# A change to a kernel

A Trainium2 kernel in raw Bass. Each change is traced through the code before it is run; then its result is given, and at the end why.

## The inputs

From the reference program:

~~~python
D_MODEL = 1024
BATCH = 1
SEQ = 128
DEPTH = 1
DEC_BATCH = 1
DEC_SEQ = 512
PAST_LEN = 128
GRID_W = 64
N_BRANCH = 4
BRANCH_WIDTH = D_MODEL // 4
FT_GROUPS = 4
FT_GROUP = BRANCH_WIDTH // FT_GROUPS
RW_HEAD = 64
RW_HEADS = BRANCH_WIDTH // RW_HEAD
RW_LORA_W = 32
RW_LORA_A = 32
RW_LORA_G = 64
RW_GN_EPS = 64e-5
GLA_HEADS = 4
GLA_DV = BRANCH_WIDTH // GLA_HEADS
GLA_DK = GLA_DV // 2
GLA_KEY_WIDTH = GLA_HEADS * GLA_DK
GLA_RANK = 16
GLA_TAU = 16.0
GLA_CHUNK = 64
CONV_W = 3
N_EXPERTS = 64
EXPERT_FF = 256
SHARED_FF = 256
TOP_K = 8
N_GROUPS = 8
TOPK_GROUPS = 4
ROUTED_SCALE = 2.5
MOE_BLOCK = 128
NORM_EPS = 1e-6
IN_SIZES = (BRANCH_WIDTH,
            BRANCH_WIDTH, BRANCH_WIDTH, BRANCH_WIDTH,
            2 * RW_LORA_W, 2 * RW_LORA_A, RW_LORA_G,
            GLA_KEY_WIDTH, GLA_KEY_WIDTH, BRANCH_WIDTH,
            2 * GLA_RANK, BRANCH_WIDTH,
            BRANCH_WIDTH, BRANCH_WIDTH, BRANCH_WIDTH,
            N_BRANCH * D_MODEL)
~~~

The reference program's inputs, by name, type and shape:

~~~text
x_prompt: float32 [1, 128, 1024]
x_sample: float32 [1, 512, 1024]
state_rwkv: float32 [1, 1, 2, 4, 64, 64]
state_gla: float32 [1, 1, 2, 4, 32, 64]
c: float32 [1, 1024]
c_ctx: float32 [1024]
w_mod: float32 [1, 1024, 6144]
b_mod: float32 [1, 6144]
g_norm_mix: float32 [1, 1024]
g_norm_ffn: float32 [1, 1024]
w_in: float32 [1, 1024, 6880]
rw_w0: float32 [1, 2, 256]
rw_w_up: float32 [1, 2, 32, 256]
rw_a0: float32 [1, 2, 256]
rw_a_up: float32 [1, 2, 32, 256]
rw_g_up: float32 [1, 64, 256]
rw_k_k: float32 [1, 256]
rw_k_a: float32 [1, 256]
rw_r_k: float32 [1, 4, 64]
rw_ln_w: float32 [1, 256]
rw_ln_b: float32 [1, 256]
gla_a_up: float32 [1, 2, 16, 128]
gla_a_b: float32 [1, 2, 128]
gla_norm: float32 [1, 256]
conv_w: float32 [1, 3, 256]
w_branch: float32 [1, 4, 256, 1024]
w_out: float32 [1, 1024, 1024]
w_router: float32 [1, 1024, 64]
b_router: float32 [1, 64]
we_gate: float32 [1, 64, 1024, 256]
we_up: float32 [1, 64, 1024, 256]
we_down: float32 [1, 64, 256, 1024]
ws_gate: float32 [1, 1024, 256]
ws_up: float32 [1, 1024, 256]
ws_down: float32 [1, 256, 1024]
g_final: float32 [1024]
~~~

## The kernel

This version passes the check below. Parts that the changes do not touch are left out, as marked.

~~~python
from contextlib import ExitStack
import numpy as np
import concourse.bass as bass
from concourse import mybir
F32, U32, I32 = mybir.dt.float32, mybir.dt.uint32, mybir.dt.int32
ALU = mybir.AluOpType
ACT = mybir.ActivationFunctionType
AX = mybir.AxisListType
P = 128
D = 1024
KD = D // P
T_LAT, T_CTX = 512, 128
T = T_LAT + T_CTX
NT = T // P
# ... lines 15 to 28 left out
(IDENT, HEADS, LT, GT, LE, GE, LEV_F, LEV_B) = (0, 1, 2, 3, 4, 5, 6, 13)
(ONES, GBLK, C_END) = (20, 21, 23)
# ... lines 31 to 36 left out
    def link(self, ins):
        ins.then_inc(self.sem, 1)
        self.k += 1
        self.eng.wait_ge(self.sem, self.base + self.k)
    def laps(self, n, per):
        return _Laps(self, n, per)
class _Laps:
    def __init__(self, chain, n, per):
        self.chain, self.n, self.per = chain, n, per
    def __enter__(self):
        c = self.chain
        self.start = c.k
        self.fori = c.eng.Fori(0, self.n)
# ... lines 50 to 83 left out
def norm_and_project(nc, m):
# ... lines 85 to 87 left out
    with Tools(nc, "norm_and_project") as a:
# ... lines 89 to 116 left out
        with nc.Block() as block:
            @block.sync
            def _(sp):
# ... lines 120 to 127 left out
                sp.dma_start(m.const[:, 0:P], m.constants[:, 0:P]).then_inc(ident_in, 16)
# ... lines 129 to 139 left out
                sp.dma_start(flat(rows[:]), m.b_mod[:, 2 * D:6 * D].to_broadcast([2, 4 * D])).then_inc(rows_in, 16)
                sp.dma_start(g_row[:], m.g_norm_ffn.to_broadcast([2, D])).then_inc(rows_in, 16)
                sp.dma_start(m.const[:, P:], m.constants[:, P:]).then_inc(const_in, 16)
# ... lines 143 to 179 left out
            def _(dve):
# ... lines 181 to 188 left out
                dve.tensor_reduce(sel[:], m.const[:, 0:P].rearrange("p (j g) -> p g j", j=GROUPS)[:, 0:2, :], AX.X, ALU.add
                                  ).then_inc(sel_ok, 1)
                for t in range(NT):
# ... lines 192 to 195 left out
                    ch.link(dve.reciprocal(rstd[:, t:t + 1], rms[:, t:t + 1]))
# ... lines 197 to 204 left out
                over_groups = lambda ap: ap.unsqueeze(2).to_broadcast([P, KD, 2])
# ... lines 206 to 235 left out
            def _(pe):
# ... lines 237 to 271 left out
                for t in range(NT):
# ... lines 273 to 275 left out
                    for k in range(KD):
                        mm = pe.transpose(ps[:, t % 2, k * P:(k + 1) * P], xn[:, t % 2, k::KD], m.const[:, 0:P])
# ... lines 278 to 361 left out
def head_sum(pe, m, ps, src):
    for c in range(2):
        for lo, hi in ((0, 512), (512, T)):
            mm = pe.matmul(ps[:, c, lo:hi], m.const[:, HEADS * P:(HEADS + 1) * P], src[:, c, lo:hi],
                           start=True, stop=True)
    return mm
def project_and_prepare(nc, m, r):
    C0 = -float(np.exp(-0.5))
    KK_AT, ZW, ZA, GATE_AT, BONUS_AT = (10, 0), ((10, 1), (12, 1)), ((11, 0), (13, 0)), (17, 0), (17, 1)
    with Tools(nc, "rwkv_prepare") as a:
# ... lines 372 to 387 left out
        with nc.Block() as block:
# ... lines 389 to 454 left out
            def _(dve):
# ... lines 456 to 463 left out
                ch.link(dve.reciprocal(rec[:], rec[:]))
                ch.link(dve.tensor_mul(kk[:], kk[:], rec[:]))
                for d in range(2):
# ... lines 467 to 471 left out
                    for c in range(2):
                        mid = half[:, c, :].unsqueeze(2).to_broadcast([P, NQ, CHUNK])
# ... lines 474 to 555 left out
def rwkv_scan(nc, m, r):
# ... lines 557 to 563 left out
    with Tools(nc, "rwkv_scan") as a:
# ... lines 565 to 583 left out
        mask = lambda n: masks[:, n, :].unsqueeze(1).to_broadcast([P, 4, C])
        asks = lambda n: masks[:, n, :].bitcast(U32).unsqueeze(1).to_broadcast([P, 4, C])
# ... lines 586 to 593 left out
        with nc.Block() as block:
# ... lines 595 to 612 left out
            def _(pool):
                pool.memset(kept[:], 0.0).then_inc(zeroed, 1)
                pool.wait_ge(masks_in, 16)
                def identity(s):
                    for d in range(2):
                        if s >= 2:
                            pool.wait_ge(U_mm[d], 2 * (s - 1))
                        pool.tensor_copy(XX[d][:, s % 2].rearrange("p k n t -> p (k n) t"),
                                         masks[:, IDENT64, :].unsqueeze(1).to_broadcast([P, 8, C])).then_inc(eye[d], 1)
# ... lines 622 to 634 left out
            def _(pe):
                ident = lambda par: m.const[rows(par), C * par:C * par + C]
# ... lines 637 to 871 left out
            def _(dve):
                def gates(d, n):
                    i = min(chunk(d, n), chunk(d, n + 1))
                    return step[d][:, :, i:i + 1].to_broadcast([P, 2, C])
                def mid(d, n):
                    q = chunk(d, n)
                    return r.mid[d][:, :, q:q + 1].to_broadcast([P, 2, C])
# ... lines 879 to 899 left out
                def grow_state(n, d):
# ... lines 901 to 915 left out
                    elif n + 1 < 2 * NT:
# ... lines 917 to 963 left out
def gla_and_merge(nc, m):
# ... lines 965 to 969 left out
    cs = lambda n: m.const[:, n * P:(n + 1) * P]
# ... lines 971 to 978 left out
    with Tools(nc, "gla_and_merge") as a:
# ... lines 980 to 1006 left out
        wide = ps[:, 4:8, :].rearrange("p (c k) n -> p c (k n)", c=2)
# ... lines 1008 to 1020 left out
        with nc.Block() as block:
            @block.sync
            def _(sp):
# ... lines 1024 to 1031 left out
                def define(r, n):
                    sp.dma_start(unused[:, r:r + n, :], m.const[:, 0:D].unsqueeze(1).to_broadcast([P, n, D])
# ... lines 1034 to 1091 left out
            def _(pe):
# ... lines 1093 to 1151 left out
                for j in range(2 * NF):
                    half_tile(j // 2, j % 2)
                    if j == 0:
                        pe.wait_ge(y_ready, 1)
                        head_sum(pe, m, wide, y).then_inc(y_mm, 1)
                    if j == 1:
                        pe.wait_ge(y_ready, 2)
                        head_sum(pe, m, wide, y2).then_inc(y_mm, 1)
                    if j == 2:
                        pe.wait_ge(up_in, 32)
                        pe.wait_ge(y_ready, 3)
                        for d in range(2):
                            at = slice(GA + 32 * d, GA + 32 * d + 16)
                            for lo, hi in ((0, 512), (512, T)):
                                mm = pe.matmul(wide[:, d, lo:hi], up[at, :], pr[at, GDGA, lo:hi], start=True, stop=True)
                        mm.then_inc(up_mm, 1)
                    if j == 3:
                        pe.wait_ge(x_out, 2)
                        for t in range(NT):
                            for c in range(2):
                                mm = pe.transpose(work[:, (2 * t + c) * P:(2 * t + c + 1) * P],
                                                  pr[:, GV + c, t * P:(t + 1) * P], m.const[:, 0:P])
# ... lines 1174 to 1176 left out
                    if j == TURN_AT:
                        pe.wait_ge(prods, 2)
                        pe.wait_ge(copied, NR)
                        for d in range(2):
                            for t in range(NT):
                                mm = pe.transpose(work[:, (NT * d + t) * P:(NT * d + t + 1) * P],
                                                  kd[:, d, t * P:(t + 1) * P], m.const[:, 0:P])
# ... lines 1184 to 1187 left out
                    if j == NORM_AT:
                        pe.wait_ge(o_ready, 1)
                        head_sum(pe, m, wide, o2).then_inc(o_sum, 1)
            @block.scalar
            def _(act):
# ... lines 1193 to 1222 left out
                for d in range(2):
                    act.activation(x[d], wide[:, d, 0:T], ACT.Identity, bias=m.vec[:, GAB + d:GAB + d + 1]
# ... lines 1225 to 1254 left out
            def _(dve):
                ch = Chain(dve, dve_chain)
                mask = m.const[:, GBLK * P:(GBLK + 2) * P]
# ... lines 1258 to 1264 left out
                def gates(d):
# ... lines 1266 to 1271 left out
                    whole = tiles(b)[:, :, P - 1:P].to_broadcast([P, NT, P])
# ... lines 1273 to 1283 left out
                def start(n):
# ... lines 1285 to 1290 left out
                    dve.tensor_sub(diff[n % BUF].rearrange("p (n w) -> p n w", w=2 * w), c,
                                   c[:, :, at:at + 1].to_broadcast([P, T // (2 * w), 2 * w])).then_inc(from_mid, 1)
# ... lines 1293 to 1307 left out
                def copy(n):
# ... lines 1309 to 1313 left out
                    for d in dirs:
                        hold = asks(cs(IDENT if li is None else (LEV_F, LEV_B)[d] + li).bitcast(U32), n)
                        c = dve.copy_predicated(
                            asks(flat(sc[d][:]), n).rearrange("p (t n) w -> p t n w", t=NT * H),
                            hold.unsqueeze(1).to_broadcast([P, NT * H, HP // w, w]),
# ... lines 1319 to 1338 left out
                ch.link(dve.scalar_tensor_tensor(out=y, in0=wide[:, :, 0:T], scalar=-1.0 / 64, in1=y, op0=ALU.mult,
# ... lines 1340 to 1343 left out
                dve.tensor_scalar(y2, wide[:, :, 0:T], 1.0 / 64, 64e-5, ALU.mult, ALU.add).then_inc(y_ready, 1)
                dve.wait_ge(y_rms, 1)
                ch.link(dve.reciprocal(y2, y2))
# ... lines 1347 to 1359 left out
                for j in range(ROUND_AT, 2 * NF):
# ... lines 1361 to 1388 left out
                    if j == NORM_AT:
                        dve.wait_ge(o_sum, 1)
                        dve.tensor_scalar(o2, wide[:, :, 0:T], 1.0 / 64, EPS, ALU.mult, ALU.add).then_inc(o_ready, 1)
                    if j == NORM_AT + 1:
                        dve.wait_ge(o_rms, 1)
                        ch.link(dve.reciprocal(o2, o2))
# ... lines 1395 to 1401 left out
                        ch.link(dve.tensor_add(to, to, part[:, (NF - 1) % 2, :]))
N_EXP, N_GRP, TOP_K, TOP_G, FF = 64, 8, 8, 4, 256
STRIP, PARTS = 32, T // 32
QUADS = N_EXP // 4
MIN_BLOCKS, MAX_BLOCKS, MAX_ROUNDS = T * TOP_K // P, 174, 44
IDX_BLOCKS = MAX_BLOCKS + 2
LARGE, SMALL = (6, 4, 4, 2), (4, 3, 3, 2)
ROUND_LARGE, ROUND_SMALL = sum(LARGE) // 4, sum(SMALL) // 4
TAB = 8
(V_EXPERT, V_DONE) = (0, 4)
COUNTS = (N_LARGE, N_SMALL, LAP_SMALL, N_LAPS, LAST_LAP, N_ROUNDS) = range(6)
(C_IOTA, C_P, C_TOK, C_REV, C_REV_P, C_LANE, C_LIMIT, C_EVEN, C_TURN, C_J, C_EDGE, C_EDGE_MORE, C_SIZE, C_SIZE_MORE,
 C_TURN_SIZE, C_DONE, C_FIRST, C_FIRST_MORE, C_CAP, C_LAST) = np.cumsum(
    [0, 64, 1, NT, 64, 1, 3, 4 * 64, 8, 3, 4, 3, 3, 3, 3, 3, 4, 64, 64, 64]).tolist()
def group(t):
    return 0 if t == CTX else 1
class Room:
    def __init__(self, *regions):
        self.regions, self.used = regions, [0] * len(regions)
    def take(self, shape, dt=F32):
        n = int(np.prod(shape[1:]))
        at = next(i for i, r in enumerate(self.regions) if self.used[i] + n <= r.shape[1])
        ap = self.regions[at][:, self.used[at]:self.used[at] + n]
        self.used[at] += n
        ap = ap if dt == F32 else ap.bitcast(dt)
        names = "abc"[:len(shape) - 1]
        sizes = dict(zip(names, shape[1:]))
        return ap.rearrange(f"p ({' '.join(names)}) -> p {' '.join(names)}", **sizes)
SLOTS, GU, DN = 4, KD * 2 * FF, 2 * D
SHARED = SLOTS - 1
def place_experts(m):
    gu, dn = m.slots[:, 0:SLOTS * GU], m.slots[:, SLOTS * GU:]
    m.w_gu = gu.rearrange("p (s j c k n) -> p s j c k n", s=SLOTS, j=2, c=2, k=KD // 2)
    m.w_dn = dn.rearrange("p (s k n) -> p s k n", s=SLOTS, k=2)
    free = flat(m.w_out_sb)
    part = lambda at, n: free[:, at:at + n]
    pairs = lambda ap: ap.rearrange("p (b f) -> p b f", b=2)
    m.exp_y, m.exp_xg = pairs(part(0, 2 * D)), pairs(part(2 * D, 2 * D))
    m.exp_xT = part(4 * D, 2 * D).rearrange("p (b k t) -> p b k t", b=2, k=KD)
    m.exp_sg, m.exp_hs, m.exp_hsT = (pairs(part(6 * D + 2 * FF * n, 2 * FF)) for n in range(3))
    m.wide = part(6 * D + 6 * FF, 4 * P).rearrange("p (j e) -> p j e", e=N_EXP)
    beyond = flat(m.proj[:])[:, KD * D + NT * D:]
# ... lines 1444 to 1449 stand in the diff
    m.shared_sg, m.shared_hs, m.shared_hsT = part(0, FF), pairs(part(FF, 2 * FF)), pairs(part(3 * FF, 2 * FF))
    m.list_f = part(5 * FF, 4 * P).rearrange("p (g q j) -> p g q j", g=4, q=4)
    m.list_u = part(5 * FF + 4 * P, P).bitcast(U32)
def output_and_route(nc, m):
    with Tools(nc, "output_and_route") as a:
        w_out = m.w_out_sb
        room = Room(m.slots[:, 0:3 * GU], m.slots[:, SLOTS * GU:SLOTS * GU + 3 * DN])
        w_r = room.take([P, KD, N_EXP])
        mod = room.take([P, 2, 3, D])
        sq = room.take([P, D])
        h2, h2_quarters = room.take([P, 2, D]), room.take([P, 2, D])
        h2T = [m.merged[:, :, t * P:(t + 1) * P] for t in range(NT)]
        ss, rms = room.take([P, NT]), room.take([P, NT])
# ... lines 1463 to 1469 stand in the diff
        idx_u, idx_g, eq_g = room.take([P, 8], U32), room.take([P, 8]), room.take([P, TOP_G, N_GRP])
        e8, idx_e = room.take([P, 8]), m.idx_e
        eq = room.take([P, NT, TOP_K, N_EXP])
        wide = room.take([P, TOP_K, N_EXP])
# ... lines 1474 to 1480 stand in the diff
        over, above = room.take([P, 4, N_EXP]), room.take([P, 4, QUADS])
        limits, even, half = room.take([P, 1]), room.take([P, QUADS // 2]), room.take([P, 1])
        large, rounds, blocks, ends = (room.take([P, QUADS]), room.take([P, QUADS]), room.take([P, QUADS]),
                                       room.take([P, 3, QUADS]))
        past, past_end, quad, start, inside, large3 = (room.take([P, 3, QUADS]), room.take([P, 3, QUADS]), *(
            room.take([P, 3]) for n in range(4)))
        turns, turn, strip, edge, edges = (room.take([P, 2, 3]), room.take([P, 2]), room.take([P, 2, 4]), room.take([P, 2, 3]),
                                           room.take([P, 2, 4, 3]))
        size, size_turn, slot = room.take([P, 2, 3]), room.take([P, 2, 3]), room.take([P, 3, 4])
        rank, found = room.take([P, 3, 4]), room.take([P, 3, 4])
        at_rank = flat(eq)[:, 0:12 * N_EXP].rearrange("p (r e) -> p r e", r=12)
        before_round, done4, scal = room.take([P, 1]), room.take([P, 4]), room.take([P, len(COUNTS)])
        begin, first, of_expert, diag2 = (room.take([P, QUADS]), room.take([P, 4, QUADS]), room.take([P, 2]),
                                          room.take([P, 2, N_EXP]))
        list_row8 = room.take([P, 2, 4])
        tab = room.take([P, TAB], I32)
        ps_mix, ps_t, ps_r = a.ps("ps_mix", [P, D]), a.ps("ps_t2", [P, D]), a.ps("ps_r", [P, 512])
        ps_gu, ps_y = a.ps("ps_gu", [P, 2 * FF]), a.ps("ps_y", [P, D])
        (w_in, r_in, mix_mm, mix_out, sq_ok, ms_ok, rms_ok, h2_ok, h2_store, turned, h2T_ok, r_mm, r_out, gu_mm, sig_ok,
         hs_ok, hs_turned, hsT_ok, y_mm, y_out, m_ok, pos_mm, pos_ok, zeroed, list_zero, addr_ok, scattered, cnt_mm,
         tab_ok, tab_store, tab_in, e_chain, quarters_ok, move_ok, move_mm, row_ok, row_mm) = a.sems(*(f"e_{n}" for n in (
            "w_in", "r_in", "mix_mm", "mix_out", "sq_ok", "ms_ok", "rms_ok", "h2_ok", "h2_store", "turned", "h2T_ok", "r_mm",
            "r_out", "gu_mm", "sig_ok", "hs_ok", "hs_turned", "hsT_ok", "y_mm", "y_out", "m_ok", "pos_mm", "pos_ok",
            "zeroed", "list_zero", "addr_ok", "scattered", "cnt_mm", "tab_ok", "tab_store", "tab_in", "chain",
            "quarters_ok", "move_ok", "move_mm", "row_ok", "row_mm")))
        list_rows, list_in = a.sems("e_list_rows", "e_list_in")
        iota_e, iota_p = rc[:, C_IOTA:C_IOTA + N_EXP], rc[:, C_P:C_P + 1]
        given = lambda at, n: rc[:, at:at + n]
        ident, ones, before = (m.const[:, n * P:(n + 1) * P] for n in (IDENT, ONES, LT))
        row = lambda ap, n: ap.unsqueeze(1).to_broadcast([P, n, ap.shape[1]])
        with nc.Block() as block:
            @block.sync
            def _(sp):
                for i, g in enumerate((0, 1)):
                    for j, r in enumerate((2, 3, 4)):
                        sp.dma_start(mod[:, g, j, :], m.mod_dram[g, r:r + 1, :].to_broadcast([P, D])
                                     ).then_inc(w_in, 16)
                sp.dma_start(w_r[:], m.w_router[0].rearrange("(p k) n -> p k n", k=KD)).then_inc(r_in, 16)
                sp.dma_start(bias[:], m.b_router.to_broadcast([P, N_EXP])).then_inc(r_in, 16)
                sp.dma_start(rc[:], m.route_constants).then_inc(r_in, 16)
                for c, ap in enumerate((m.ws_gate, m.ws_up)):
                    sp.dma_start(m.w_gu[:, SHARED, :, c].rearrange("p j k n -> p j (k n)"),
# ... lines 1523 to 1532 left out
                sp.dma_start(m.table[:], m.tab_dram.rearrange("b c -> (b c)").unsqueeze(0)).then_inc(tab_in, 16)
# ... lines 1534 to 1536 left out
            def _(pool):
# ... lines 1538 to 1548 left out
                def scatter(t):
                    pool.wait_ge(addr_ok, t + 1)
                    for j in range(TOP_K):
# ... lines 1552 to 1562 left out
                pool.wait_ge(scattered, 16 * NT * TOP_K)
# ... lines 1564 to 1643 left out
            def _(act):
# ... lines 1645 to 1665 left out
                for t in range(NT):
# ... lines 1667 to 1671 left out
                    act.activation(score[:, t, :], ps_r[:, 0:N_EXP], ACT.Sigmoid).then_inc(r_out, 1)
# ... lines 1673 to 1678 left out
            def _(dve):
# ... lines 1680 to 1686 left out
                    ch.link(dve.tensor_mul(h2[:, t % 2, :], ps_mix[:], mod[:, g, 0, :]))
                    dve.tensor_add(m.x[:, t, :], m.x[:, t, :], h2[:, t % 2, :]).then_inc(mix_out, 1)
                def norm(t):
                    g = group(t)
                    dve.wait_ge(sq_ok, t + 1)
                    dve.tensor_scalar(ss[:, t:t + 1], ss[:, t:t + 1], 1.0 / D, EPS, ALU.mult, ALU.add
                                      ).then_inc(ms_ok, 1)
                    dve.wait_ge(rms_ok, t + 1)
                    ch.link(dve.reciprocal(rms[:, t:t + 1], rms[:, t:t + 1]))
                    ch.link(dve.scalar_tensor_tensor(out=h2[:, t % 2, :], in0=m.x[:, t, :], scalar=rms[:, t:t + 1],
                                                     in1=mod[:, g, 2, :], op0=ALU.mult, op1=ALU.mult))
                    dve.tensor_add(h2[:, t % 2, :], h2[:, t % 2, :], mod[:, g, 1, :]).then_inc(h2_ok, 1)
                def silu(t):
                    dve.wait_ge(sig_ok, t + 1)
                    if t >= 2:
                        dve.wait_ge(hs_turned, t - 1)
                    ch.link(dve.tensor_mul(hs[:, t % 2, :], sg[:], ps_gu[:, 0:FF]))
                    dve.tensor_mul(hs[:, t % 2, :], hs[:, t % 2, :], ps_gu[:, FF:]).then_inc(hs_ok, 1)
                def choose(t):
                    dve.wait_ge(r_out, t + 1)
                    ch.link(dve.tensor_add(sel[:], score[:, t, :], bias[:]))
                    for g in range(N_GRP):
                        s = dve.max(top[:, g, :], sel[:, g * 8:(g + 1) * 8])
                    ch.link(s)
                    ch.link(dve.tensor_add(gs[:], top[:, :, 0], top[:, :, 1]))
                    ch.link(dve.max(g8[:], gs[:]))
                    ch.link(dve.max_index(idx_u[:], g8[:], gs[:]))
                    ch.link(dve.tensor_copy(idx_g[:], idx_u[:]))
                    ch.link(dve.tensor_tensor(eq_g[:], iota_e[:, 0:N_GRP].unsqueeze(1).to_broadcast([P, TOP_G, N_GRP]),
                                              idx_g[:, 0:TOP_G].unsqueeze(2).to_broadcast([P, TOP_G, N_GRP]),
                                              ALU.is_equal))
                    ch.link(dve.tensor_reduce(gm[:], eq_g[:].rearrange("p j g -> p g j"), AX.X, ALU.add))
                    ch.link(dve.tensor_scalar(pen[:], gm[:], 1.0, 1e30, ALU.subtract, ALU.mult))
                    members = lambda ap: ap.rearrange("p (g e) -> p g e", e=8)
                    of_group = lambda ap: ap.unsqueeze(2).to_broadcast([P, N_GRP, 8])
                    ch.link(dve.tensor_mul(members(selm[:]), members(sel[:]), of_group(gm[:])))
                    ch.link(dve.tensor_add(members(selm[:]), members(selm[:]), of_group(pen[:])))
                    ch.link(dve.max(e8[:], selm[:]))
                    ch.link(dve.max_index(idx_u[:], e8[:], selm[:]))
                    ch.link(dve.tensor_copy(idx_e[:, t, :], idx_u[:]))
                    ch.link(dve.tensor_tensor(eq[:, t], row(iota_e, TOP_K),
                                              idx_e[:, t, :].unsqueeze(2).to_broadcast([P, TOP_K, N_EXP]),
# ... lines 1729 to 1739 stand in the diff
                    dve.wait_ge(pos_ok, t + 1)
                    ch.link(dve.tensor_mul(wide[:], eq[:, t], row(pos_in[:], TOP_K)))
                    ch.link(dve.tensor_reduce(pos8[:, t, :], wide[:], AX.X, ALU.add))
                    ch.link(dve.scalar_tensor_tensor(out=addr[:, t, :], in0=idx_e[:, t, :], scalar=float(T),
                                                     in1=pos8[:, t, :], op0=ALU.mult, op1=ALU.add))
                    dve.tensor_copy(addr_u[:, t, :], addr[:, t, :]).then_inc(addr_ok, 1)
                dve.wait_ge(w_in, 16 * 6)
                residual(0)
                norm(0)
                dve.wait_ge(r_in, 16 * 6)
                ch.link(dve.tensor_copy(tok_u[:], rc[:, C_TOK:C_TOK + NT]))
                residual(1)
                norm(1)
                for t in range(NT):
                    if t + 2 < NT:
                        residual(t + 2)
                    if t >= 1:
                        places(t - 1)
                    if t + 2 < NT:
                        norm(t + 2)
                    elif t + 2 == NT:
                        silu(0)
                    choose(t)
                places(NT - 1)
                silu(1)
                dve.wait_ge(cnt_mm, 1)
                ch.link(dve.tensor_copy(cnt[:], ps_r[:, 0:N_EXP]))
                ch.link(dve.scalar_tensor_tensor(out=key[:], in0=cnt[:], scalar=float(N_EXP), in1=given(C_REV, N_EXP),
                                                 op0=ALU.mult, op1=ALU.add))
                ch.link(dve.tensor_mul(tmp[:], cnt[:], ident[:, 0:N_EXP]))
                ch.link(dve.tensor_reduce(cnt_p[:], tmp[:], AX.X, ALU.add))
                ch.link(dve.scalar_tensor_tensor(out=key_p[:], in0=cnt_p[:], scalar=float(N_EXP), in1=given(C_REV_P, 1),
                                                 op0=ALU.mult, op1=ALU.add))
                ch.link(dve.tensor_scalar(hit[:], key[:], key_p[:], None, ALU.is_gt))
                ch.link(dve.tensor_reduce(rank_p[:], hit[:], AX.X, ALU.add))
                ch.link(dve.tensor_scalar(hit[:], iota_e, rank_p[:], None, ALU.is_equal))
                ch.link(dve.tensor_scalar(moved[:, 0, :], hit[:], cnt_p[:], None, ALU.mult))
                dve.tensor_scalar(moved[:, 1, :], hit[:], iota_p, None, ALU.mult).then_inc(move_ok, 1)
                dve.wait_ge(move_mm, 1)
                ch.link(dve.tensor_copy(flat(by_rank), ps_r[:, 0:2 * N_EXP]))
                by = lambda ap, *shape: ap.to_broadcast([P, *shape])
                ch.link(dve.tensor_tensor(over[:], by(by_rank[:, 0:1, :], 4, N_EXP),
                                          given(C_LIMIT, 4 * N_EXP).rearrange("p (r e) -> p r e", r=4), ALU.is_gt))
                ch.link(dve.tensor_reduce(above[:], over[:].rearrange("p r (j g) -> p r g j", j=4), AX.X, ALU.max))
                ch.link(dve.tensor_reduce(limits[:], above[:, 0, :], AX.X, ALU.add))
                ch.link(dve.tensor_scalar(even[:], given(C_EVEN, QUADS // 2), limits[:], None, ALU.is_lt))
                ch.link(dve.tensor_reduce(half[:], even[:], AX.X, ALU.add))
                ch.link(dve.tensor_scalar(half[:], half[:], 1.0, None, ALU.max))
                ch.link(dve.tensor_scalar(large[:], given(C_IOTA, QUADS), 0.5, half[:], ALU.mult, ALU.is_lt))
                ch.link(dve.tensor_reduce(rounds[:], above[:, 1:4, :].rearrange("p r g -> p g r"), AX.X, ALU.add))
# ... lines 1790 to 1792 left out
                for lane, of in enumerate((blocks, blocks, rounds)):
                    ch.link(dve.tensor_tensor_scan(ends[:, lane, :], ones[:, 0:QUADS], of[:], 0.0, ALU.mult, ALU.add))
                ch.link(dve.tensor_tensor(past[:], ends[:], by(given(C_LANE, 3).unsqueeze(2), 3, QUADS), ALU.is_le))
                ch.link(dve.tensor_reduce(quad[:], past[:], AX.X, ALU.add))
                ch.link(dve.tensor_mul(past_end[:], past[:], ends[:]))
                ch.link(dve.tensor_reduce(start[:], past_end[:], AX.X, ALU.max))
                ch.link(dve.tensor_sub(inside[:], given(C_LANE, 3), start[:]))
                ch.link(dve.tensor_scalar(large3[:], quad[:], 0.5, half[:], ALU.mult, ALU.is_lt))
                ch.link(dve.tensor_tensor(turns[:], by(inside[:, 0:2].unsqueeze(2), 2, 3),
                                          by(given(C_TURN, 3).unsqueeze(1), 2, 3), ALU.is_ge))
                ch.link(dve.tensor_reduce(turn[:], turns[:], AX.X, ALU.add))
                ch.link(dve.scalar_tensor_tensor(out=inside[:, 0:2], in0=turn[:], scalar=-float(ROUND_LARGE), in1=inside[:, 0:2],
                                                 op0=ALU.mult, op1=ALU.add))
                ch.link(dve.scalar_tensor_tensor(out=strip[:], in0=by(inside[:, 0:2].unsqueeze(2), 2, 4), scalar=4.0,
                                                 in1=by(given(C_J, 4).unsqueeze(1), 2, 4), op0=ALU.mult, op1=ALU.add))
                wider = by(large3[:, 0:2].unsqueeze(2), 2, 3)
                ch.link(dve.tensor_mul(edge[:], wider, by(given(C_EDGE_MORE, 3).unsqueeze(1), 2, 3)))
                ch.link(dve.tensor_add(edge[:], edge[:], by(given(C_EDGE, 3).unsqueeze(1), 2, 3)))
                ch.link(dve.tensor_tensor(edges[:], by(strip[:].unsqueeze(3), 2, 4, 3), by(edge[:].unsqueeze(2), 2, 4, 3),
                                          ALU.is_ge))
                ch.link(dve.tensor_reduce(slot[:, 0:2, :], edges[:], AX.X, ALU.add))
                ch.link(dve.tensor_copy(slot[:, 2, :], given(C_J, 4)))
                ch.link(dve.scalar_tensor_tensor(out=rank[:], in0=slot[:], scalar=float(QUADS), in1=by(quad[:].unsqueeze(2), 3, 4),
                                                 op0=ALU.mult, op1=ALU.add))
                ch.link(dve.tensor_tensor(at_rank[:], row(iota_e, 12), by(flat(rank).unsqueeze(2), 12, N_EXP), ALU.is_equal))
                ch.link(dve.tensor_mul(at_rank[:], at_rank[:], row(by_rank[:, 1, :], 12)))
                ch.link(dve.tensor_reduce(flat(found), at_rank[:], AX.X, ALU.add))
                ch.link(dve.tensor_mul(size[:], wider, by(given(C_SIZE_MORE, 3).unsqueeze(1), 2, 3)))
                ch.link(dve.tensor_add(size[:], size[:], by(given(C_SIZE, 3).unsqueeze(1), 2, 3)))
                ch.link(dve.tensor_mul(size_turn[:], by(turn[:].unsqueeze(2), 2, 3), by(given(C_TURN_SIZE, 3).unsqueeze(1), 2, 3)))
                ch.link(dve.tensor_sub(size[:], size_turn[:], size[:]))
                ch.link(dve.tensor_mul(edges[:], edges[:], by(size[:].unsqueeze(2), 2, 4, 3)))
                ch.link(dve.tensor_reduce(list_row8[:], edges[:], AX.X, ALU.add))
                ch.link(dve.tensor_add(list_row8[:], list_row8[:], strip[:]))
                ch.link(dve.scalar_tensor_tensor(out=list_row8[:], in0=by(turn[:].unsqueeze(2), 2, 4), scalar=float(LARGE[0]),
# ... lines 1828 to 1833 left out
                ch.link(dve.tensor_reduce(before_round[:], past[:, 2, :], AX.X, ALU.max))
# ... lines 1835 to 1854 left out
                ch.link(dve.tensor_mul(first[:], by(large[:].unsqueeze(1), 4, QUADS), by_slot(C_FIRST_MORE)))
                ch.link(dve.tensor_add(first[:], first[:], by_slot(C_FIRST)))
                ch.link(dve.scalar_tensor_tensor(out=first[:], in0=by(begin[:].unsqueeze(1), 4, QUADS), scalar=4.0, in1=first[:],
                                                 op0=ALU.mult, op1=ALU.add))
                for n, of in enumerate((flat(first), given(C_CAP, N_EXP))):
                    ch.link(dve.tensor_mul(tmp[:], of, hit[:]))
                    ch.link(dve.tensor_reduce(of_expert[:, n:n + 1], tmp[:], AX.X, ALU.add))
# ... lines 1862 to 1868 left out
                ch.link(dve.tensor_copy(m.iota_e, iota_e))
# ... lines 1870 to 1872 left out
                ch.link(dve.tensor_copy(m.list_f, m.list_u.rearrange("p (g j) -> p g j", g=4).unsqueeze(2).to_broadcast(
                    [P, 4, 4, P // 4])))
def combine(a, m, ps, rows_ready):
    RING, ON_PE, LAPS = TOP_K, 5, 2
    room = Room(m.slots)
# ... lines 1878 to 1887 left out
    def on_sync(sp):
        for g in range(2):
            sp.dma_start(gate[:, g, :], m.mod_dram[g, 5:6, :].to_broadcast([P, D])).then_inc(vec_in, 16)
        sp.dma_start(gf[:], m.g_final.unsqueeze(0).to_broadcast([P, D])).then_inc(vec_in, 16)
# ... lines 1892 to 1898 left out
    def on_gpsimd(pool):
        rows_ready(pool)
        for n in range(NT * TOP_K):
            t, j = n // TOP_K, order[n % TOP_K]
            if t >= LAPS and j < ON_PE:
                pool.wait_ge(used, (t - LAPS) * ON_PE + j + 1)
            elif t >= LAPS:
                pool.wait_ge(added, (t - LAPS) * (TOP_K - ON_PE) + j - ON_PE + 1)
# ... lines 1907 to 1927 left out
    def on_vector(dve):
        rows_ready(dve)
        ch = Chain(dve, chain)
        def diagonals(t):
            dve.tensor_mul(diag[:, t % 2], m.const[:, 0:P].unsqueeze(1).to_broadcast([P, ON_PE, P]),
                           m.weight[:, t, 0:ON_PE].unsqueeze(2).to_broadcast([P, ON_PE, P])).then_inc(diag_ok, 1)
# ... lines 1934 to 1936 left out
        for t in range(NT):
            acc = m.acc[:, t, :]
            for j in range(ON_PE, TOP_K):
                dve.wait_ge(got[t % LAPS][j], 16 * (t // LAPS + 1))
                dve.scalar_tensor_tensor(out=acc, in0=rows[:, t % LAPS, j, :], scalar=m.weight[:, t, j:j + 1],
                                         in1=acc, op0=ALU.mult, op1=ALU.add).then_inc(added, 1)
                dve.wait_ge(added, t * (TOP_K - ON_PE) + j - ON_PE + 1)
# ... lines 1944 to 1954 left out
            ch.link(dve.reciprocal(rms[:, t:t + 1], rms[:, t:t + 1]))
# ... lines 1956 to 1960 left out
def experts(nc, m):
    Q = 4
    with Tools(nc, "experts") as a:
# ... lines 1964 to 1978 left out
        ident = m.const[:, 0:P]
        pool_done, list_turn, list_ok = a.sems("b_pool_done", "b_list_turn", "b_list_ok")
        list2_in, list2_ok, list2_turn, y_chain = a.sems("b_list2_in", "b_list2_ok", "b_list2_turn", "b_y_chain")
        pos8, at_row, at_cap, turns3 = m.pos8, *(a.sb(n, [P, NT, TOP_K]) for n in ("at_row", "at_cap", "turns3"))
# ... lines 1983 to 1985 left out
        def entry(eng, row, c, low, top):
            return eng.value_load(m.table[0:1, bass.ds(TAB * row + c, 1)], min_val=low, max_val=top)
# ... lines 1988 to 1994 left out
        with nc.Block() as block:
            @block.sync
            def _(sp):
                total = laps(sp)
                of = lambda ap, e: ap[0][bass.ds(e, 1)]
# ... lines 2000 to 2003 left out
                def load_gu(e, s):
                    for c, ap in enumerate((m.we_gate, m.we_up)):
                        sp.dma_start(w_gu[:, s, :, c].rearrange("p j k n -> p j (k n)"),
                                     of(ap, e).rearrange("a (p j k) n -> p (a j) (k n)", j=2, k=KD // 2)
                                     ).then_inc(gu_in[s], 16)
                def load_dn(e, s):
                    down = of(m.we_down, e).rearrange("a (k p) n -> k p (a n)", p=P)
# ... lines 2011 to 2038 left out
                with sp.Fori(2, n) as v:
# ... lines 2040 to 2050 left out
            def _(pool):
# ... lines 2052 to 2086 left out
                with pool.Fori(2, n) as i:
# ... lines 2088 to 2099 left out
            def _(pe):
# ... lines 2101 to 2181 left out
                with pe.Fori(0, n_large) as i:
                    rounds(LARGE, 1, 2 * i, i)
                with pe.Fori(0, n_small) as i:
# ... lines 2185 to 2187 left out
            def _(act):
# ... lines 2189 to 2192 left out
                def copy_y(b, i):
                    act.wait_ge(y_mm, 4 * i + 2 * b + 2)
                    act.wait_ge(y_store[b], 16 * i)
                    act.activation(y[:, b, 512:D], ps_y[:, 512:D], ACT.Copy).then_inc(y_half_ok[1][b], 1)
# ... lines 2197 to 2199 left out
                def lap(i):
                    gate(0, i)
                    copy_y(1, i - 1)
                    copy_hs(0, i)
                    gate(1, i)
                    copy_y(0, i)
# ... lines 2206 to 2223 left out
                gate(1, 0)
                copy_y(0, 0)
                copy_hs(1, 0)
                lap(1)
                with act.Fori(2, n) as i:
                    lap(i)
                copy_y(1, last_lap(act))
                sum_scalar(act)
            @block.vector
            def _(dve):
                n = laps(dve)
                dve.wait_ge(list_turn, 1)
                dve.tensor_scalar(idx_all[:, 0:P, :].rearrange("p r g -> p g r"),
                                  ps_gu[:, 0, :].rearrange("p (g r) -> p g r", g=Q),
                                  float(Q), m.vec[:, QUAD:QUAD + 1], ALU.mult, ALU.add).then_inc(list_ok, 1)
                def turn_x(b, i):
                    dve.wait_ge(gathered[b], 16 * Q * i + 16 * Q)
                    dve.wait_ge(gu_mm, 2 * i + b - 1)
                    dve.transpose(xT[:, b].rearrange("p k (g j) -> p k g j", g=Q),
                                  xg[:, b, :].rearrange("p (g k i) -> p k g i", g=Q, k=KD)).then_inc(xT_ok[b], 1)
                def swish(b, i):
                    dve.wait_ge(sig_ok[b], i + 1)
                    dve.wait_ge(hs_turned[b], i)
                    dve.tensor_mul(hs[:, b, :], sg[:, b, :], ps_gu[:, b, 0:FF]).then_inc(mul_ok[b], 1)
                    dve.wait_ge(mul_ok[b], i + 1)
                    dve.tensor_mul(hs[:, b, :], hs[:, b, :], ps_gu[:, b, FF:]).then_inc(hs_ok[b], 1)
                def copy_y(b, i):
                    dve.wait_ge(y_mm, 4 * i + 2 * b + 1)
                    dve.wait_ge(y_store[b], 16 * i)
                    dve.tensor_copy(y[:, b, 0:512], ps_y[:, 0:512]).then_inc(y_half_ok[0][b], 1)
                def lap(i):
                    swish(0, i)
                    copy_y(1, i - 1)
                    turn_x(0, i + 1)
                    swish(1, i)
                    copy_y(0, i)
                    turn_x(1, i + 1)
                ch = Chain(dve, y_chain)
                row = lambda ap: ap.unsqueeze(1).to_broadcast([P, TOP_K, N_EXP])
                def rows_of(t):
                    ch.link(dve.tensor_tensor(m.wide, row(m.iota_e), m.idx_e[:, t, :].unsqueeze(2).to_broadcast(
                        [P, TOP_K, N_EXP]), ALU.is_equal))
# ... lines 2266 to 2271 stand in the diff
                    for r in (2, 3):
                        ch.link(dve.scalar_tensor_tensor(out=m.product[:, 0:NT, 0:TOP_K], in0=at_cap[:], scalar=float(r), in1=pos8,
                                                         op0=ALU.mult, op1=ALU.is_le))
                        ch.link(dve.tensor_add(turns3[:], turns3[:], m.product[:, 0:NT, 0:TOP_K]))
                    ch.link(dve.scalar_tensor_tensor(out=at_cap[:], in0=at_cap[:], scalar=float(ROUND_LARGE * P), in1=turns3[:],
                                                     op0=ALU.subtract, op1=ALU.mult))
                    ch.link(dve.tensor_sub(at_row[:], at_row[:], at_cap[:]))
                    dve.tensor_copy(m.y_row[:], at_row[:]).then_inc(y_rows_ok, 1)
                for t in (3, 4):
                    dve.wait_ge(s_sig, t - 2)
                    if t == 4:
                        dve.wait_ge(s_turned, 1)
                    dve.tensor_mul(m.shared_hs[:, t % 2, :], m.shared_sg, ps_sgu[:, 0, :]).then_inc(s_mul, 1)
                    dve.wait_ge(s_mul, t - 2)
                    dve.tensor_mul(m.shared_hs[:, t % 2, :], m.shared_hs[:, t % 2, :], ps_sgu[:, 1, :]).then_inc(s_hs_ok, 1)
                for b in range(2):
                    dve.wait_ge(gathered[b], 16 * Q)
                    dve.transpose(xT[:, b].rearrange("p k (g j) -> p k g j", g=Q),
                                  xg[:, b, :].rearrange("p (g k i) -> p k g i", g=Q, k=KD)).then_inc(xT_ok[b], 1)
                dve.wait_ge(list2_in, 64)
                dve.tensor_copy(m.list_f, m.list_u.rearrange("p (g j) -> p g j", g=4).unsqueeze(2).to_broadcast(
                    [P, 4, 4, P // 4])).then_inc(list2_ok, 1)
                dve.wait_ge(list2_turn, 1)
# ... lines 2295 to 2324 stand in the diff
                sum_vector(dve)
def trunk_kernel(nc, dram):
    m = Stage()
    m.cond, m.lora, m.vectors, m.w_mix = (
        dram["cond"], dram["lora"], dram["vectors"], dram["w_mix"])
    m.w_merge, m.constants, m.route_constants, m.dft_channel = (
        dram["w_merge"], dram["constants"], dram["route_constants"], dram["dft_channel"])
    m.dft_lat, m.dft_ctx, m.x_prompt, m.x_sample = (
        dram["dft_lat"], dram["dft_ctx"], dram["x_prompt"], dram["x_sample"])
    m.state_rwkv, m.state_gla, m.w_mod, m.b_mod = (
        dram["state_rwkv"], dram["state_gla"], dram["w_mod"], dram["b_mod"])
    m.g_norm_mix, m.g_norm_ffn, m.rw_g_up, m.gla_a_up = (
        dram["g_norm_mix"], dram["g_norm_ffn"], dram["rw_g_up"], dram["gla_a_up"])
    m.w_out, m.w_router, m.b_router, m.we_gate = (
        dram["w_out"], dram["w_router"], dram["b_router"], dram["we_gate"])
    m.we_up, m.we_down, m.ws_gate, m.ws_up = (
        dram["we_up"], dram["we_down"], dram["ws_gate"], dram["ws_up"])
    m.ws_down, m.g_final, m.y_prompt, m.y_sample = (
        dram["ws_down"], dram["g_final"], dram["y_prompt"], dram["y_sample"])
    m.rwkv_masks = dram["rwkv_masks"]
    m.new_rwkv, m.new_gla = (
        dram["new_rwkv"], dram["new_gla"])
    scratch = lambda name, shape, dt=F32: nc.dram_tensor(name, shape, dt, kind="Internal").ap()
    m.mod_dram = scratch("mod_dram", [2, 6, D])
    m.hT_dram = scratch("hT_dram", [P, KD, T])
    m.h2_dram = scratch("h2_dram", [T, D])
    m.list_dram = scratch("list_dram", [N_EXP * T, 1], U32)
    m.tab_dram = scratch("tab_dram", [MAX_ROUNDS, TAB], I32)
    m.y_dram = scratch("y_dram", [MAX_BLOCKS * P, D])
    with Tools(nc, "trunk_kernel") as whole:
        m.const = whole.sb("const", [P, C_END * P])
        m.vec = whole.sb("vec", [P, N_VEC])
        m.zero = whole.sb("zero", [P, 1])
        with ExitStack() as branch_life:
            m.proj = branch_life.enter_context(nc.sbuf_tensor("proj", [P, N_MIX, T], F32, side="right"))
            m.branch_life, m.front = branch_life, ExitStack()
            m.hT = m.front.enter_context(nc.sbuf_tensor("hT", [P, KD, T], F32, side="right"))
            m.w_ring = m.front.enter_context(nc.sbuf_tensor("w_tiles", [P, MIX_RING, KD * P], F32, side="right"))
            norm_and_project(nc, m)
            m.merge_life = ExitStack()
            rwkv(nc, m)
            m.merged = whole.sb("merged", [P, KD, T])
# ... lines 2367 to 2372 left out
            m.weight = whole.sb("weight", [P, NT, TOP_K])
            m.y_row = whole.sb("y_row", [P, NT, TOP_K], U32)
# ... lines 2375 to 2377 left out
            m.extra = whole.sb("extra", [P, 704 + NT * TOP_K])
# ... lines 2379 to 2409 left out
    ch = np.kron(np.eye(2), one)
# ... lines 2411 to 2436 left out
def route_constants():
    p = np.arange(P)[:, None]
    row = lambda *v: np.broadcast_to(np.array(v), (P, len(v)))
# ... lines 2440 to 2443 left out
    out = np.concatenate([row(*range(N_EXP)), p, p + P * np.arange(NT)[None], row(*range(N_EXP - 1, -1, -1)), N_EXP - 1 - p,
                          p, p + P, p, row(*limits), row(*range(0, QUADS, 2)),
                          row(*(ROUND_LARGE * r for r in (1, 2, 3))), row(0, 1, 2, 3),
                          row(*ends(small)), row(*(ends(large) - ends(small))),
                          row(*small[:-1]), row(*(large - small)[:-1]), row(*np.diff(large)),
                          row(*-(-np.cumsum(small) // 4)), row(*each(starts(small))), row(*each(starts(large) - starts(small))),
                          row(*each(large))], axis=1).astype(np.float32)
# ... lines 2451 to 2475 left out
~~~

## The check

Each version is built for the chip and then run in the instruction-level simulator with its race detector on. The run must end, and the outputs must be finite and agree with the reference within bounds. A version can fail by a data race, a semaphore race, a deadlock, NaN or inf, wrong values, a read of memory that it has not written, or a refusal by the build. The simulator fills memory that was never written with NaN and refuses most reads of bytes that still belong to an earlier tile. The race detector takes semaphore waits and drains, with what follows from them, as order. Queue order serves between TensorE's matmuls and transposes, except in the row-tile case below; on another engine it does not order a compute instruction's write after an earlier compute instruction's read, whatever the distance. It also counts as data races, when nothing orders them, two engines on one PSUM bank and 32-partition quadrant, reads included; two matmuls from different row tiles of one tiling mode into one bank and quadrant; and two Pool instructions in which different Q7 cores both read or both write the same 16 partitions, the cores being counted from each operand's start partition. A wait on an engine's compute instruction covers its earlier compute instructions. Most reads of SBUF or PSUM bytes last written under another tensor's name are refused, padding included.

## Change 1, to the kernel above

~~~diff
--- before.py
+++ after.py
@@ -1444,6 +1444,9 @@
     m.idx_all = beyond[:, 0:4 * IDX_BLOCKS].bitcast(U32).rearrange("p (r g) -> p r g", g=4)
     m.pos8 = beyond[:, 4 * IDX_BLOCKS:4 * IDX_BLOCKS + NT * TOP_K].rearrange("p (t j) -> p t j", t=NT)
     extra = m.extra[:]
+    levels = m.const[:, LEV_F * P:ONES * P]
+    m.score = levels[:, 0:NT * N_EXP].rearrange("p (t e) -> p t e", t=NT)
+    m.wsum = levels[:, NT * N_EXP:NT * N_EXP + 1]
     m.product = extra[:, 0:TOP_K * N_EXP].rearrange("p (j e) -> p j e", e=N_EXP)
     m.iota_e, m.first_cap = extra[:, 512:512 + N_EXP], extra[:, 576:576 + 2 * N_EXP].rearrange("p (c e) -> p c e", c=2)
     m.idx_e = extra[:, 704:704 + NT * TOP_K].rearrange("p (t j) -> p t j", t=NT)
@@ -1463,7 +1466,7 @@
         sg, hs, hsT = m.shared_sg, m.shared_hs, m.shared_hsT
         bias = room.take([P, N_EXP])
         rc = room.take([P, C_LAST])
-        score = room.take([P, NT, N_EXP])
+        score = m.score
         sel, selm, chosen = room.take([P, N_EXP]), room.take([P, N_EXP]), room.take([P, NT, N_EXP])
         top, gs, g8, gm, pen = (room.take(s) for n, s in (("top", [P, N_GRP, 8]), ("gs", [P, 8]), ("g8", [P, 8]),
                                                        ("gm", [P, 8]), ("pen", [P, 8])))
@@ -1474,7 +1477,6 @@
         pos_in, pos8, addr = room.take([P, N_EXP]), m.pos8, room.take([P, NT, 8])
         addr_u, tok_u = room.take([P, NT, 8], U32), room.take([P, NT], U32)
         no_token = room.take([P, N_EXP * T // P], U32)
-        wsum = room.take([P, 1])
         cnt, key, tmp, hit = (room.take([P, N_EXP]) for n in ("cnt", "key", "tmpe", "hit"))
         cnt_p, key_p, rank_p = (room.take([P, 1]) for n in range(3))
         moved, by_rank = room.take([P, 2, N_EXP]), room.take([P, 2, N_EXP])
@@ -1729,11 +1731,6 @@
                                               ALU.is_equal))
                     dve.tensor_reduce(chosen[:, t, :], eq[:, t].rearrange("p j e -> p e j"), AX.X, ALU.add
                                       ).then_inc(m_ok, 1)
-                    ch.link(dve.tensor_mul(wide[:], eq[:, t], row(score[:, t, :], TOP_K)))
-                    ch.link(dve.tensor_reduce(m.weight[:, t, :], wide[:], AX.X, ALU.add))
-                    ch.link(dve.tensor_reduce(wsum[:], m.weight[:, t, :], AX.X, ALU.add))
-                    ch.link(dve.reciprocal(wsum[:], wsum[:]))
-                    ch.link(dve.tensor_scalar(m.weight[:, t, :], m.weight[:, t, :], wsum[:], 2.5, ALU.mult, ALU.mult))
                 def places(t):
                     dve.wait_ge(pos_mm, t + 1)
                     dve.tensor_copy(pos_in[:], ps_r[:, 128:128 + N_EXP]).then_inc(pos_ok, 1)
@@ -2266,6 +2263,14 @@
                     for n, to in enumerate((at_row, at_cap)):
                         ch.link(dve.tensor_mul(m.product, m.wide, row(m.first_cap[:, n, :])))
                         ch.link(dve.tensor_reduce(to[:, t, :], m.product, AX.X, ALU.add))
+                def weights_of(t):
+                    ch.link(dve.tensor_tensor(m.wide, row(m.iota_e), m.idx_e[:, t, :].unsqueeze(2).to_broadcast(
+                        [P, TOP_K, N_EXP]), ALU.is_equal))
+                    ch.link(dve.tensor_mul(m.product, m.wide, row(m.score[:, t, :])))
+                    ch.link(dve.tensor_reduce(m.weight[:, t, :], m.product, AX.X, ALU.add))
+                    ch.link(dve.tensor_reduce(m.wsum, m.weight[:, t, :], AX.X, ALU.add))
+                    ch.link(dve.reciprocal(m.wsum, m.wsum))
+                    ch.link(dve.tensor_scalar(m.weight[:, t, :], m.weight[:, t, :], m.wsum, 2.5, ALU.mult, ALU.mult))
                 def rows_done():
                     ch.link(dve.tensor_add(at_row[:], at_row[:], pos8))
                     ch.link(dve.tensor_tensor(turns3[:], at_cap[:], pos8, ALU.is_le))
@@ -2295,30 +2300,16 @@
                 ch.link(dve.tensor_scalar(idx_all[:, P:IDX_BLOCKS, :].rearrange("p r g -> p g r"),
                                           ps_sgu[:].rearrange("p a (b r) -> p (a b) r", b=2)[:, :, 0:HALF2],
                                           float(Q), m.vec[:, QUAD:QUAD + 1], ALU.mult, ALU.add))
-                swish(0, 0)
-                rows_of(0)
-                turn_x(0, 1)
-                swish(1, 0)
-                copy_y(0, 0)
-                rows_of(1)
-                turn_x(1, 1)
-                swish(0, 1)
-                copy_y(1, 0)
-                rows_of(2)
-                turn_x(0, 2)
-                swish(1, 1)
-                copy_y(0, 1)
-                rows_of(3)
-                turn_x(1, 2)
-                swish(0, 2)
-                copy_y(1, 1)
-                rows_of(4)
-                turn_x(0, 3)
-                swish(1, 2)
-                copy_y(0, 2)
-                rows_done()
-                turn_x(1, 3)
-                with dve.Fori(3, n) as i:
+                meanwhile = [lambda t=t: of(t) for t in range(NT) for of in (rows_of, weights_of)] + [rows_done]
+                for blk in range(12):
+                    b, i = blk % 2, blk // 2
+                    swish(b, i)
+                    if blk:
+                        copy_y(1 - b, i - 1 + b)
+                    if meanwhile:
+                        meanwhile.pop(0)()
+                    turn_x(b, i + 1)
+                with dve.Fori(6, n) as i:
                     lap(i)
                 last = last_lap(dve)
                 copy_y(1, last)
~~~

### Trace

1. The hunks, in the diff's order:
 - `place_experts`: new views `m.score` (320 columns) and `m.wsum` (1 column) over `m.const[:, LEV_F * P:ONES * P]`.
 - `output_and_route`: `score` becomes `m.score`.
 - The same stage loses its private `wsum`.
 - `choose(t)` loses the five linked DVE instructions that formed `m.weight`.
 - `experts`, DVE: a new `weights_of(t)` uses `m.wide`, `m.product`, `m.score`, `m.wsum`, `m.weight`, `m.iota_e` and `m.idx_e`.
 - `experts`, DVE: the hand-written interleaving becomes a loop of 12 blocks fed by a list `meanwhile`, and the loop bound changes from `Fori(3, n)` to `Fori(6, n)`.

2. Sizes of the new views. LEV_F = 6 and ONES = 20, so `levels` spans columns 768 to 2560, which is 1792 columns. `m.score` takes 0:320 and `m.wsum` takes 320:321. Both fit, in fp32 SBUF, and `.rearrange("p (t e) -> p t e", t=NT)` gives [128, 5, 64], the shape that was taken from the room before. No new space is needed.

3. Does anything in the last stages still need the level masks? The readers printed are in `gla_and_merge`: `cs(... (LEV_F, LEV_B)[d] + li)` on DVE, and the `define` DMA that reads `m.const[:, 0:D]`, which reaches columns 768 to 1023. In `output_and_route` the constants are `(IDENT, ONES, LT)`, that is columns 0:128, 2560:2688 and 256:384; `experts` and `combine` use `m.const[:, 0:P]`. None of these meets 768 to 1089. How the stage boundary orders the ACT write of `score` after the `define` DMA is in lines left out, so that order cannot be settled from the printed lines. The bytes carry the name of `m.const` on both sides, so the name rule is met.

4. Who writes `m.score` before it is read? `act.activation(score[:, t, :], ps_r[:, 0:N_EXP], ACT.Sigmoid).then_inc(r_out, 1)` for t = 0 to 4. DVE waits `dve.wait_ge(r_out, t + 1)` in `choose(t)`, up to r_out = 5, before it enters `experts`. A later DVE read of score[:, 4] is thus behind that wait. `m.iota_e` and `m.idx_e` were written in the earlier stage and are already read by `rows_of`. This closes.

5. The removed lines in `choose`. They carried no semaphore apart from the chain, which counts itself through `self.k`. The instruction now last is the `chosen` reduction with `m_ok`, which reads `eq[:, t]`. Next on DVE comes `residual`/`places`, or `norm`; `places(t)` only reads `eq[:, t]`, and `wide` is written there with links on both sides. The later overwrite of `flat(eq)` as `at_rank` follows many waits: `cnt_mm` and each chain link made after the reduction, and a wait on an engine's compute instruction covers its earlier compute instructions. This closes.

6. Operand legality in `weights_of`. `row` in this scope is `ap.unsqueeze(1).to_broadcast([P, TOP_K, N_EXP])`, so `row(m.score[:, t, :])` is [128, 8, 64], matching `m.wide` and `m.product` (512 columns of `extra`). The reduction over X gives [128, 8] for `m.weight[:, t, :]`, then [128, 1] for `m.wsum`. The final `tensor_scalar` takes a [P, 1] scalar at fp32. Each step is linked, so the read of `m.wsum` as scalar comes after a semaphore wait, which by the Trainium skill's VectorE page removes the stale read; the automatic DRAIN after each DVE op does not make such a same-engine read safe.

7. The block loop by hand. blk 0: b = 0, i = 0: `swish(0, 0)`, no copy, `turn_x(0, 1)`. blk 1: `swish(1, 0)`, `copy_y(0, 0)`, `turn_x(1, 1)`. blk 2: `swish(0, 1)`, `copy_y(1, 0)`, `turn_x(0, 2)`. blk 5: `swish(1, 2)`, `copy_y(0, 2)`, `turn_x(1, 3)`, which is where the old text ended. blk 11: `swish(1, 5)`, `copy_y(0, 5)`, `turn_x(1, 6)`. `lap(6)` then begins with `swish(0, 6)`, `copy_y(1, 5)`. The sequence joins up exactly.

8. Is n always at least 6? MIN_BLOCKS = 640 * 8 / 128 = 40 blocks, and a lap handles b = 0 and b = 1, so there are about 20 laps or more. The six unrolled laps do not overrun. This closes.

9. What does `meanwhile` hold? The line is `[lambda t=t: of(t) for t in range(NT) for of in (rows_of, weights_of)] + [rows_done]`. There are 10 lambdas plus `rows_done`, 11 items for 12 blocks, and `pop(0)` takes them in order. The question is what `of` means when a lambda runs. `t` is frozen by the default `t=t`. `of` is not: it is a free variable of the lambda, looked up in the comprehension's scope at call time. The calls happen in the block loop, after the comprehension has finished, when `of` holds its last value, `weights_of`.

10. The calls therefore are: blk 0 `weights_of(0)`, blk 1 `weights_of(0)`, blk 2 and 3 `weights_of(1)`, and so on to blk 8 and 9 `weights_of(4)`, then blk 10 `rows_done()`. The `of = lambda ap, e` in the sync function is local to that function and plays no part. `rows_of` is never called for any t. The repeated `weights_of(t)` is harmless, since it recomputes the same values.

11. What depended on `rows_of`? It holds `dve.tensor_reduce(to[:, t, :], m.product, AX.X, ALU.add)` for `to` in `(at_row, at_cap)`. These are fresh tensors of this stage: `*(a.sb(n, [P, NT, TOP_K]) for n in ("at_row", "at_cap", "turns3"))`. The other printed writes to them are in `rows_done`, where the first is `ch.link(dve.tensor_add(at_row[:], at_row[:], pos8))`, which reads `at_row` before writing it. The second reads `at_cap[:]` in `turns3 = at_cap <= pos8`. No printed line fills either beforehand.

12. What happens at blk 10? The first instruction of `rows_done` reads all 40 columns of `at_row` with no write under that name. Bytes that held a tensor of an earlier stage make the read refused; bytes never written hold NaN. Either way it is a read of unwritten memory. Were it let through, `dve.tensor_copy(m.y_row[:], at_row[:])` would turn it into gather rows for `combine`, out of range or meaningless.

13. Remaining place: `m.weight` in `combine`. `rows_done` is last in the list, and its `y_rows_ok` increment comes after all `weights_of` links, so a reader that waits for it would see finished weights. The body of `rows_ready` is left out.

14. Weighing. The late binding of `of` is certain on every schedule and needs no timing: `rows_of` is dropped and `rows_done` reads `at_row` unwritten. The DMA order of step 3 is unsettled and only possible. The forecast is a failure by a read of memory never written (or still another tensor's) at `dve.tensor_add(at_row[:], at_row[:], pos8)`, with NaN on the way as the nearest alternative.

Verdict before the run: it reads memory that it has not written, or goes out of bounds (chance of passing: 3 in 100).

### Result

The version read memory that it had not written, or went out of bounds.

~~~text
RuntimeError: Attempt to read data for sbuf tensor at_row_7814 (id: 108) accessed memory that's potentially conflicting with
  - hT_back (line 959, 
~~~

## Trying a fix

Steps 9 to 12 found this fault. The message's `at_row_7814` is the `at_row` that `rows_done` reads first, and `hT_back` is an earlier tensor whose bytes it now covers; the message is cut after "(line 959, ". The repair must bind `of` for each lambda, as `t=t` already does for `t`.

~~~diff
--- before.py
+++ after.py
@@ -2301,5 +2301,5 @@
                                           ps_sgu[:].rearrange("p a (b r) -> p (a b) r", b=2)[:, :, 0:HALF2],
                                           float(Q), m.vec[:, QUAD:QUAD + 1], ALU.mult, ALU.add))
-                meanwhile = [lambda t=t: of(t) for t in range(NT) for of in (rows_of, weights_of)] + [rows_done]
+                meanwhile = [lambda t=t, of=of: of(t) for t in range(NT) for of in (rows_of, weights_of)] + [rows_done]
                 for blk in range(12):
                     b, i = blk % 2, blk // 2
~~~

With `of=of` the eleven calls alternate `rows_of(t)` and `weights_of(t)` for t = 0 to 4 and then run `rows_done()`, so all 40 columns of `at_row` and `at_cap` are written before they are read. Both helpers share `m.wide` and `m.product`, but every instruction is linked. The remaining risks are the left-out lines: a stage boundary that must order the score writes after the `define` DMA, and readers of `m.weight` that may wait for something earlier than `y_rows_ok`. Chance of passing: 85 in 100.

The patched version passed the check.

The run confirms the cure on the simulator; the patched version was not run on a chip. All of the change is kept and no order is added. "The repair must bind `of`" is too strong, since direct calls of `rows_of(t)` and `weights_of(t)` in the block loop would do too. The pass settles the risks from left-out lines named in the forecast only for the simulator.

## Why change 1 failed

The deciding rule is Python's: a free name in a lambda is looked up at the call, while a default is fixed at creation. Before the change, direct calls of `rows_of(0)` to `rows_of(4)` filled both tensors before `rows_done()`.

A chip would be harmed (not run): `m.y_row` would be computed from leftover data in `at_row` and `at_cap`, so the expert rows would be wrong.

The trace in hindsight. The forecast was right, and steps 9 to 12 decided it. One small slip: step 5 says "Next on DVE comes `residual`/`places`, or `norm`"; after `choose(t)` comes `residual` or `places`, since `places` precedes `norm` in each later trip. Step 12 left open NaN or another tensor's bytes; the message settles it as another tensor's. Step 3 left the order of the `score` write after the `define` DMA to left-out lines; the patched version keeps that placement and the simulator did not object. Step 8 rests partly on the left-out `laps`, and step 13 on the left-out `rows_ready`.

To carry over. When hand-written calls are replaced by a list of lambdas run later, check for each name in the lambda whether it is bound at creation or looked up at the call, and then list the calls that really run.
